# A change to a kernel

A Trainium2 kernel in raw Bass. Each change is traced through the code before it is run; then its result is given, and at the end why.

## The inputs

From the reference program:

~~~python
D_MODEL = 1024
BATCH = 1
SEQ = 2048
DEPTH = 1
CTX_LEN = 256
GRID_W = 64
F32 = jnp.float32
EPS = 1e-6
N_MOD = 6
D_MIX = D_MODEL
D_LRU = D_MIX // 2
LRU_BLOCKS = 8
LRU_BLOCK_DIM = D_LRU // LRU_BLOCKS
CONV_W = 4
LRU_C = 8.0
D_RET = D_MIX - D_LRU
RET_HEADS = 4
RET_HEAD_DIM = D_RET // RET_HEADS
RET_CHUNK = 128
ROPE_BASE = 10000.0
N_EXPERTS = 64
TOP_K = 6
N_GROUPS = 8
TOP_GROUPS = 4
D_EXPERT = D_MODEL // 4
D_SHARED = D_EXPERT
ROUTE_SCALE = 2.5
MOE_BLOCK = 128
kernel_name = "hybrid_lru_retention_moe_dit_block"
_drawn_inputs = setup_inputs
def setup_inputs(seed: int = 0) -> dict:
    key = jax.random.key(seed)
    ks = jax.random.split(key, 28)
    def nrm(k, shape, scale):
        return jax.random.normal(k, shape, F32) * scale
    u = jax.random.uniform(ks[15], (DEPTH, 2, D_LRU), F32, minval=0.9, maxval=0.999)
    s = u ** (1.0 / LRU_C)
    return {
        'x': nrm(ks[0], (BATCH, SEQ, D_MODEL), 1.0),
        'c': nrm(ks[1], (BATCH, D_MODEL), 1.0),
        'ctx': nrm(ks[2], (BATCH, CTX_LEN, D_MODEL), 1.0),
        'c_ctx': nrm(ks[3], (D_MODEL,), 1.0),
        'w_mod': nrm(ks[4], (DEPTH, D_MODEL, N_MOD * D_MODEL), D_MODEL ** -0.5),
        'b_mod': nrm(ks[5], (DEPTH, N_MOD * D_MODEL), 0.01),
        'norm_mix': 1.0 + nrm(ks[6], (DEPTH, D_MODEL), 0.01),
        'norm_ffn': 1.0 + nrm(ks[7], (DEPTH, D_MODEL), 0.01),
        'w_in': nrm(ks[8], (DEPTH, D_MODEL, 2 * D_LRU + 4 * D_RET), D_MODEL ** -0.5),
        'conv_w': nrm(ks[9], (DEPTH, CONV_W, D_LRU), CONV_W ** -0.5),
        'conv_b': nrm(ks[10], (DEPTH, D_LRU), 0.01),
        'lru_w_rec': nrm(ks[11], (DEPTH, 2, LRU_BLOCKS, LRU_BLOCK_DIM, LRU_BLOCK_DIM), LRU_BLOCK_DIM ** -0.5),
        'lru_b_rec': nrm(ks[12], (DEPTH, 2, D_LRU), 0.01),
        'lru_w_in': nrm(ks[13], (DEPTH, 2, LRU_BLOCKS, LRU_BLOCK_DIM, LRU_BLOCK_DIM), LRU_BLOCK_DIM ** -0.5),
        'lru_b_in': nrm(ks[14], (DEPTH, 2, D_LRU), 0.01),
        'lru_lambda': jnp.log(s) - jnp.log1p(-s),
        'w_out': nrm(ks[16], (DEPTH, D_MIX, D_MODEL), D_MIX ** -0.5),
        'w_router': nrm(ks[17], (DEPTH, D_MODEL, N_EXPERTS), D_MODEL ** -0.5),
        'b_router': nrm(ks[18], (DEPTH, N_EXPERTS), 0.01),
        'w_exp_gate': nrm(ks[19], (DEPTH, N_EXPERTS, D_MODEL, D_EXPERT), D_MODEL ** -0.5),
        'w_exp_up': nrm(ks[20], (DEPTH, N_EXPERTS, D_MODEL, D_EXPERT), D_MODEL ** -0.5),
        'w_exp_down': nrm(ks[21], (DEPTH, N_EXPERTS, D_EXPERT, D_MODEL), D_EXPERT ** -0.5),
        'w_sh_gate': nrm(ks[22], (DEPTH, D_MODEL, D_SHARED), D_MODEL ** -0.5),
        'w_sh_up': nrm(ks[23], (DEPTH, D_MODEL, D_SHARED), D_MODEL ** -0.5),
        'w_sh_down': nrm(ks[24], (DEPTH, D_SHARED, D_MODEL), D_SHARED ** -0.5),
        'norm_final': 1.0 + nrm(ks[25], (D_MODEL,), 0.01),
    }
def setup_inputs(seed=0):
    import zlib
    import numpy as np
    out = dict(_drawn_inputs(seed))
    spreads = {}
    factors = {'lru_b_rec': 6.16, 'lru_b_in': 4.414, 'norm_final': 5.312}
    for name, (base, spread) in spreads.items():
        noise = np.random.default_rng([zlib.crc32(name.encode()), seed]).standard_normal(out[name].shape)
        drawn = base * np.exp(spread * noise) if base else spread * noise
        out[name] = __import__('jax').numpy.asarray(drawn.astype(out[name].dtype))
    for name, factor in factors.items():
        out[name] = (out[name] * factor).astype(out[name].dtype)
    return out
~~~

## The kernel

This version passes the check below. Parts that the changes do not touch are left out, as marked.

~~~python
from contextlib import ExitStack
import numpy as np
import concourse.bass as bass
from concourse import mybir
F32 = mybir.dt.float32
F32R = mybir.dt.float32r
I32 = mybir.dt.int32
U32 = mybir.dt.uint32
ALU = mybir.AluOpType
ACT = mybir.ActivationFunctionType
AX = mybir.AxisListType
P = 128
D = 1024
KC = D // P
SEQ = 2048
CTX = 256
NT = SEQ // P
NC = CTX // P
GT = 4
NG = NT // GT
HEADS = 4
DH = 128
HD = HEADS * DH
D_LRU = 512
NCT = D_LRU // P
# ... lines 26 to 29 left out
D_EXP = 256
EPS = 1e-6
ROUTE_SCALE = 2.5
# ... lines 33 to 40 left out
    def __init__(self, eng, sem, base=0):
        self.eng, self.sem, self.base, self.n = eng, sem, base, 0
    def of(self, instruction, next_apart=False):
        self.n += 1
        instruction.then_inc(self.sem, 1)
        self.eng.wait_ge(self.sem, self.base + self.n)
        if next_apart:
            self.eng.nop(nofuse=True)
def wait_apart(eng, semaphore, value):
    if not isinstance(value, int) or value > 0:
        eng.wait_ge(semaphore, value)
        eng.nop(nofuse=True)
def clear(nc, semaphores):
    with nc.Block() as block:
        @block.gpsimd
        def _(pool):
# ... lines 57 to 73 left out
def places(steps, held):
    last = [-1] * len(held)
    count = [0] * len(held)
    at, loads = [], {}
    for s, (_, _, tile) in enumerate(steps):
# ... lines 79 to 89 left out
def front(nc, for_dma, io, mod_d, hx_d, xa_d, ga_d, kr_d, rec_d, yl_d, h2_d, sum_d, list_d, sf, ident):
    N_HEAD, N_REST = 4, 8
    HALF = KC // 2
# ... lines 93 to 96 left out
    before = [0] + [NCT + i * 2 * NCT for i in range(NG)]
# ... lines 98 to 102 left out
        first = sum(turns[i][:c])
        return range(first, first + turns[i][c]) if i + 1 < n_groups else range(0)
    def summed(i, c):
        first = 0 if i == 0 else (i - 1) * sum(sums) + sum(sums[:c])
# ... lines 107 to 110 left out
    def loads(i, j):
# ... lines 112 to 114 left out
    S = passes()
# ... lines 116 to 135 left out
    def stored_out(s):
        p, n, _ = S[s]
# ... lines 138 to 140 left out
    with ExitStack() as ctx:
        def sb(name, shape, dt=F32, held_by=ctx):
            return held_by.enter_context(nc.sbuf_tensor(name, shape, dt))
        def sem(name):
            return ctx.enter_context(nc.semaphore(name))
        def dma_sem(name):
            return for_dma.enter_context(nc.semaphore(name))
# ... lines 148 to 151 left out
        with ExitStack() as first:
# ... lines 153 to 166 left out
            scale = sb("scale", [P, KC, 2], held_by=first)
# ... lines 168 to 214 left out
        x_loaded = [[dma_sem(f"x_loaded{p}{j}") for j in range(GT)] for p in range(2)]
        tanh_done, silu_own, silu_done, mm_done = sem("tanh_done"), sem("silu_own"), sem("silu_done"), sem("mm_done")
        row_done, col_done = sem("row_done"), sem("col_done")
        scale_own, scale_done, consts_set = sem("scale_own"), sem("scale_done"), sem("consts_set")
        sq_done, rstd_own, rstd_done, z_done, t_done = (sem(n) for n in "sq_done rstd_own rstd_done z_done t_done".split())
# ... lines 220 to 239 left out
        sf_done, sbd_done, state_done, zeroed = sem("sf_done"), sem("sbd_done"), sem("state_done"), sem("sb_zeroed")
# ... lines 241 to 243 left out
        a_done, tl_done, a2_done, s2_done, beta_done = (sem(n) for n in "a_done tl_done a2_done s2_done beta_done".split())
# ... lines 245 to 262 left out
        def o_free(eng, s):
            if s >= 2:
                p, n, _ = S[s - 2]
# ... lines 266 to 276 left out
        def _(sp):
# ... lines 278 to 320 left out
            def store_y(c):
                sp.wait_ge(y_done, c + 1)
                dst = yl_d.rearrange("m p (c t) -> c p m t", c=NCT)[c]
                sp.dma_start(dst, yg[:].rearrange("p (m t) -> p m t", t=P)).then_inc(y_stored, 16)
            for i, c in steps():
# ... lines 326 to 336 left out
                if c < tiles[i]:
                    sp.wait_ge(lo_done, (i + 1) * KC)
                    dst = hx_d[first_tile[i] + c].rearrange("p a n -> p (a n)")
# ... lines 340 to 428 left out
        def _(pool):
# ... lines 430 to 440 left out
            def load_rest(q):
# ... lines 442 to 445 left out
                src = io["w_mod_rest"][q // 2, :, q % 2 * HALF * 512:(q % 2 + 1) * HALF * 512]
# ... lines 447 to 529 left out
        def _(act):
# ... lines 531 to 589 left out
            def gate_tanh(i, ns):
                c, d = i // 2, i % 2
                for n in ns:
# ... lines 593 to 600 left out
                    act.activation((tr, ti)[n % 2][:, lo:hi], ps_g[:, k % 4, 0:hi - lo], ACT.Tanh,
                                   bias=hbias[:, c, d, n % 2:n % 2 + 1], scale=0.5).then_inc(gt_done, 1)
# ... lines 603 to 654 left out
        def _(dve):
# ... lines 656 to 739 left out
            def row(b):
# ... lines 741 to 857 left out
            for s, (p, n, tile) in enumerate(S):
                if s == 1:
                    settled(dve)
                if p in (0, 2):
# ... lines 862 to 868 left out
                    else:
                        dve.wait_ge(rope_loaded[x % 2], (x // 2 + 1) * 16)
                        done = kr_done if p == 0 else qr_done
# ... lines 872 to 896 left out
        def _(pe):
# ... lines 898 to 963 left out
            def free(s):
                if s < 2:
                    pe.wait_ge(ga_done, n_ga(n_groups - 1, chunks[NG] - 2 + s) + 1)
                else:
                    p, n, _ = S[s - 2]
# ... lines 969 to 1014 left out
            for s, (p, n, tile) in enumerate(S):
# ... lines 1016 to 1022 left out
                if unit(s, 0) is not None:
                    gates(unit(s, 0), range(0, GATES // 2))
# ... lines 1025 to 1031 stand in the diff
        def sem(name):
            return ctx.enter_context(nc.semaphore(name))
        self.br = sb("b_router_s", [P, N_EXP])
# ... lines 1035 to 1039 left out
        self.th = sb("tanh_s", [P, N_EXP])
        self.s = sb("s_r", [P, N_EXP])
        self.sbias = sb("s_biased", [P, N_EXP])
# ... lines 1043 to 1048 left out
        self.gm = sb("group_mask", [P, N_GROUPS])
        self.gb = sb("group_low", [P, N_GROUPS])
# ... lines 1051 to 1053 left out
        self.sel = sb("sel", [P, TOP_K])
        self.ssum = sb("sel_sum", [P, 1])
        self.slot = sb("slot_f", [P, TOP_K])
# ... lines 1057 to 1069 stand in the diff
        eng.wait_ge(semaphore, value)
def half(n, par):
# ... lines 1072 to 1080 stand in the diff
    tops.of(dve.tensor_tensor(R.gs[:], R.gt[:, :, 0], R.gt[:, :, 1], ALU.add), next_apart=True)
    tops.of(dve.max(R.m8[:], R.gs[:]), next_apart=True)
    tops.of(dve.max_index(R.i8[:], R.m8[:], R.gs[:]))
    tops.of(dve.tensor_copy(R.f8[:], R.i8[:]))
    four = [P, N_GROUPS, TOP_GROUPS]
# ... lines 1086 to 1096 stand in the diff
    each = [P, TOP_K, N_EXP]
    tops.of(dve.tensor_tensor(R.eq6[:, b], R.iota[:, None, :].broadcast_to(each),
                              R.f8[:, 0:TOP_K, None].broadcast_to(each), ALU.is_equal))
    wait_over_zero(dve, R.rank_done, t)
    dve.tensor_reduce(R.chosen[:], R.eq6[:, b].rearrange("p j e -> p e j"), AX.X, ALU.add).then_inc(R.chosen_done, 1)
    tops.of(dve.tensor_tensor(R.prod[:], R.eq6[:, b], R.s[:, None, :].broadcast_to(each), ALU.mult))
# ... lines 1103 to 1111 stand in the diff
    for i in range(2):
        last = pe.matmul(ps[:, i * N_EXP:(i + 1) * N_EXP], R.order[:, i], R.chosen[:], start=True, stop=True)
    last.then_inc(R.rank_done, 1)
def place(dve, R, t, b, ps):
    slots = Count(dve, R.slot_own, t * 3)
    dve.wait_ge(R.rank_done, t + 1)
# ... lines 1118 to 1133 left out
def mixer_out(nc, for_dma, io, mod_d, hx_d, rec_d, yl_d, h2_d, h2t_d, sum_d, list_d, sf, ident, R, pre, pre_loaded):
    with ExitStack() as ctx:
        def sb(name, shape, dt=F32):
            return ctx.enter_context(nc.sbuf_tensor(name, shape, dt))
        semaphores = []
        def sem(name, held_by=ctx):
            semaphores.append(held_by.enter_context(nc.semaphore(name)))
            return semaphores[-1]
        def dma_sem(name):
            return sem(name, for_dma)
        wo = [sb("w_out_hi", [P, KC, D]), sb("w_out_lo", [P, KC, D])]
        wr = sb("w_router_s", [P, KC, N_EXP])
        dmat = sb("dmat_s", [P, HD])
        xi = sb("xi_s", [P, 2, HD])
        gc = sb("gc_m", [P, HEADS])
        g1 = sb("g1_row", [P, D])
# ... lines 1150 to 1155 stand in the diff
        yl = [sb("yl_hi", [P, 2, NCT * P]), sb("yl_lo", [P, 2, NCT * P])]
        q_t = sb("q_t", [P, HD])
        qf_t = sb("qf_t", [P, HD])
        qb_t = sb("qb_t", [P, HD])
        at = sb("scores_t", [P, HD])
        sfs = sb("sf_m", [P, 2, HD])
        sfd = sb("sf_decayed", [P, HD])
# ... lines 1163 to 1167 left out
        x1 = sb("x1", [P, 2, D])
# ... lines 1169 to 1176 left out
        ps_u = ctx.enter_context(nc.psum_tensor("ps_u", [P, 2, 512], F32))
        ps_t = ctx.enter_context(nc.psum_tensor("ps_tr", [P, 2, 512], F32))
        ps_q = ctx.enter_context(nc.psum_tensor("ps_qt", [P, 512], F32))
        ps_y = ctx.enter_context(nc.psum_tensor("ps_yt", [P, 512], F32))
        c_loaded = dma_sem("m_c_loaded")
        wo_loaded = [dma_sem(f"wo_loaded{k}") for k in range(4)]
        rec_loaded = [dma_sem("rec_loaded0"), dma_sem("rec_loaded1")]
# ... lines 1184 to 1201 stand in the diff
            for n in range(-1, 5):
                step(n, n % 2)
# ... lines 1204 to 1208 left out
        def wo_raw(k):
            return (x1, h2)[k % 4 // 2][:, k % 2]
        def on(n, lag):
            return not isinstance(n, int) or 0 <= n - lag < NT
        def wait(eng, semaphore, value):
            if not isinstance(value, int) or value > 0:
                eng.wait_ge(semaphore, value)
        def row(t):
            return bass.ds(t, 1)
        @block.sync
        def _(sp):
            def step(n, par):
                if on(n, -1):
                    wait_apart(sp, o_done, n)
                    wait_apart(sp, y_done, n)
                    if not isinstance(n, int) or n >= 1:
                        wait_apart(sp, sf_done, n + 1)
                    src = rec_d[row(n + 1)].rearrange("a p n -> (a p) n")
                    sp.dma_start(rec[:, 1 - par], src).then_inc(rec_loaded[1 - par], 16)
                if on(n, 2):
                    sp.wait_ge(h2_done, n - 1)
                    sp.dma_start(h2_d[bass.ds((n - 2) * P, P)], h2[:, par]).then_inc(h2_stored[par], 16)
                    sp.wait_ge(ht_copied, (n - 1) * 2)
# ... lines 1232 to 1245 stand in the diff
                             (R.order[:].rearrange("p d n -> p (d n)"), io["order"]), (R.iota[:], io["iota"]),
                             (R.kcol[:], io["kcol"]), (R.token[:], io["token"]), (R.carry[:], io["list_base"]),
# ... lines 1248 to 1257 stand in the diff
            step(0, 0)
            for k in range(4, KC):
                sp.wait_ge(wo_lo, k - 3)
                sp.dma_start(wo_raw(k), io["w_out"][:, k]).then_inc(wo_loaded[k - 4], 16)
            for n in range(1, 3):
                step(n, n % 2)
            sp.dma_start(pre[:].rearrange("p a (c n) -> p (a c) n", n=512),
                         io["experts"][0, 0:8].rearrange("c p n -> p c n")).then_inc(pre_loaded, 16)
# ... lines 1266 to 1272 left out
                sp.wait_ge(h2_stored[b], 16 * NT // 2)
                sp.wait_ge(x1_stored[b], 16 * NT // 2)
# ... lines 1275 to 1282 stand in the diff
                    wait(pool, o_done, n)
                    pool.tensor_tensor(qb_t[:], q_t[:], xi[:, 1], ALU.mult).then_inc(qb_done, 1)
                    wait(pool, sf_done, n + 1)
# ... lines 1286 to 1291 stand in the diff
                    t = n - 2
                    wait(pool, h2s_done, t - 1)
                    wait_apart(pool, sqx_done, t + 1)
                    pool.tensor_scalar(rstd[:, par:par + 1], ssq[:, par:par + 1], 1.0 / D, EPS,
                                       ALU.mult, ALU.add).then_inc(rstd_own, 1)
                    pool.wait_ge(rstd_own, t + 1)
                    pool.tensor_tensor(rstd[:, par:par + 1], rstd[:, par:par + 1], mhalf[:], ALU.pow).then_inc(rstd_done, 1)
                    pool.wait_ge(h2s_done, t + 1)
                    pool.tensor_tensor(h2[:, par], h2[:, par], b2[:], ALU.add).then_inc(h2_done, 1)
                if on(n, 4):
                    enlist(pool, R, n - 4, par, list_d)
                if on(n, 0):
                    wait(pool, y_done, n)
                    wait_apart(pool, sqo_done, (n + 1) * HEADS)
# ... lines 1306 to 1316 stand in the diff
            def step(n, par):
# ... lines 1318 to 1324 stand in the diff
                    act.wait_ge(yt_done, n)
# ... lines 1326 to 1332 stand in the diff
                    wait(act, rstd_done, n - 3)
                    act.activation(sq_x[:], x1[:, par], ACT.Square, accum_out=ssq[:, par:par + 1]).then_inc(sqx_done, 1)
                if on(n, 0):
                    act.wait_ge(x_loaded[par], (half(n, par) + 1) * 32)
                    wait(act, u1_done, n - 1)
                    act.activation(yl[0][:, par].bitcast(F32R), yl_raw[:, par], ACT.Copy).then_inc(yl_hi, 1)
                if on(n, 2):
                    for b in range(2):
                        act.wait_ge(ht_done, (n - 2) * 2 + b + 1)
                        wait(act, r_done, n - 2)
                        wait(act, ht_stored, (n - 2) * 16)
                        act.activation(h2_t[:, b * 4:(b + 1) * 4].rearrange("p k t -> p (k t)"), ps_t[:, b],
                                       ACT.Copy).then_inc(ht_copied, 1)
                if on(n, 0):
                    act.wait_ge(o_done, n + 1)
                    wait(act, rh_done, n)
                    wait(act, sqo_done, n * HEADS)
# ... lines 1350 to 1373 stand in the diff
                    dve.tensor_tensor(y_t[1][:].bitcast(F32R), ps_y[:], y_t[0][:], ALU.subtract).then_inc(yt_lo, 1)
# ... lines 1375 to 1384 stand in the diff
                    t = n - 2
                    dve.wait_ge(rstd_done, t + 1)
                    wait(dve, h2_stored[par], half(t, par) * 16)
                    wait(dve, ht_done, (t - 1) * 2)
                    dve.scalar_tensor_tensor(h2[:, par], x1[:, par], rstd[:, par:par + 1], a2[:],
                                             ALU.mult, ALU.mult).then_inc(h2s_done, 1)
                if on(n, 4):
                    place(dve, R, n - 4, par, ps_q)
                if on(n, 3):
                    choose(dve, R, n - 3, 1 - par)
                if on(n, 1):
                    t, b = n - 1, 1 - par
# ... lines 1397 to 1406 stand in the diff
                    for h in range(HEADS):
                        e = slice(h * DH, (h + 1) * DH)
                        last = dve.scalar_tensor_tensor(y[:, e], ps_o[:, e], rh[:, h:h + 1],
                                                        rec[:, par, 5 * HD + h * DH:5 * HD + (h + 1) * DH], ALU.mult, ALU.mult)
                    last.then_inc(y_done, 1)
                if isinstance(n, int) and n == NT + 1:
                    place(dve, R, NT - 2, 1 - par, ps_q)
                if isinstance(n, int) and n == 0:
                    for k in range(KC):
                        dve.wait_ge(wo_hi, k + 1)
                        dve.tensor_tensor(wo[1][:, k].bitcast(F32R), wo_raw(k), wo[0][:, k], ALU.subtract).then_inc(wo_lo, 1)
# ... lines 1418 to 1422 left out
        def _(pe):
            def out_products(i, x, first, start, stop):
                for p, (a, b) in enumerate(((0, 0), (0, 1), (1, 0))):
                    for k in range(NCT):
                        last = pe.matmul(ps_u[:, i], x[a][:, k * P:(k + 1) * P].bitcast(F32R),
# ... lines 1428 to 1430 left out
            pe.wait_ge(c_loaded, 16 * N_CONST)
            def step(n, par):
                q = 1 - par
# ... lines 1434 to 1439 stand in the diff
                                            ident[:])
                    last.then_inc(qt_done, 1)
                if on(n, 1):
# ... lines 1443 to 1452 stand in the diff
                    pe.wait_ge(y_done, n)
                    wait(pe, yt_lo, n - 1)
# ... lines 1455 to 1457 left out
                if on(n, 0):
                    pe.wait_ge(qt_copied, n + 1)
                    wait(pe, th_done, n - 2)
                    for h in range(HEADS):
                        e = slice(h * DH, (h + 1) * DH)
# ... lines 1463 to 1469 stand in the diff
                if on(n, 1):
                    pe.wait_ge(yt_lo, n)
                    for i, u_done in enumerate((u0_done, u1_done)):
                        out_products(i, y_t, NCT, False, True).then_inc(u_done, 1)
                if on(n, 2):
                    pe.wait_ge(h2_done, n - 1)
                    for i in range(2):
                        wait(pe, ht_copied, (n - 3) * 2 + i + 1)
# ... lines 1478 to 1543 left out
    both = []
# ... lines 1545 to 1551 left out
def constants():
# ... lines 1553 to 1571 left out
    xi = np.exp(np.stack([(i + 1)[None] * g[:, None], (128 - i)[None] * g[:, None]]))
    out["xi"] = np.repeat(xi.reshape(1, -1), P, 0).astype(np.float32)
    return out
def experts(nc, for_dma, io, mod_d, h2_d, h2t_d, sum_d, list_d, ident, R, pre, pre_loaded, blocks_row, ends_row):
    RING = 2
    WE = KC * 2 * D_EXP
    WD = D_EXP // P * D
    W = WE + WD
    CHUNK = 1024
    N_GU, N_D = WE // CHUNK, WD // CHUNK
    STAGES = WE // D
    with ExitStack() as ctx:
        def sb(name, shape, dt=F32):
            return ctx.enter_context(nc.sbuf_tensor(name, shape, dt))
        semaphores = []
        def sem(name, held_by=ctx):
            semaphores.append(held_by.enter_context(nc.semaphore(name)))
            return semaphores[-1]
        def dma_sem(name):
            return sem(name, for_dma)
        w_raw = sb("w_exp", [P, RING * W])
# ... lines 1593 to 1598 left out
        th = sb("tanh_e", [P, 2, D_EXP])
# ... lines 1600 to 1609 left out
        ps_h = ctx.enter_context(nc.psum_tensor("ps_h", [P, 2, 512], F32))
        ps_x = ctx.enter_context(nc.psum_tensor("ps_x", [P, 2, 512], F32))
# ... lines 1612 to 1619 stand in the diff
        gathered = [dma_sem("gathered0"), dma_sem("gathered1")]
        g2_loaded = dma_sem("g2_loaded")
        xt_done, xt_hi, xt_lo, h_done, th_done, hs_own, hg_done = (
            sem(n) for n in "ext_done ext_hi ext_lo eh_done eth_done ehs_own ehg_done".split())
        ht_done, ht_hi, ht_lo, d_done, y_done = (sem(n) for n in "eht_done eht_hi eht_lo ed_done ey_done".split())
        gu_hi, gu_lo, wd_hi, wd_lo = (sem(n) for n in "gu_hi gu_lo wd_hi wd_lo".split())
        tab_own, bcol_done, brow_done, rows_done = sem("tab_own"), sem("bcol_done"), sem("brow_done"), sem("rows_done")
# ... lines 1627 to 1633 left out
        def iterations(eng, step, after=lambda k: None):
# ... lines 1635 to 1644 left out
        def wait(eng, semaphore, value):
            if not isinstance(value, int) or value > 0:
                eng.wait_ge(semaphore, value)
# ... lines 1648 to 1658 left out
        def at_change(eng, at, split, pieces):
# ... lines 1660 to 1665 left out
            with eng.If(first):
                for i in pieces:
                    split(e, i)
        def piece(e, i):
            return bass.ds(e % RING * W + i * CHUNK, CHUNK)
        def raw(e, i):
            if isinstance(e, int) and e == 0 and i < N_GU:
                return pre[:, i]
# ... lines 1674 to 1713 stand in the diff
                    load_free(r * RING + i, i)
            for e in range(NE // RING * RING, NE):
                load_free(e, e % RING)
        @block.gpsimd
        def _(pool):
            pool.memset(ones[:], 1.0).then_inc(rows_done, 1)
            def split(e, i):
                pool.wait_ge(wd_hi, e * N_D + i - N_GU + 1)
                pool.tensor_tensor(w[1][:, piece(e, i)].bitcast(F32R), raw(e, i), w[0][:, piece(e, i)],
                                   ALU.subtract).then_inc(wd_lo, 1)
# ... lines 1724 to 1783 left out
            pool.wait_ge(take_loaded[0], (n + 2) * 16)
# ... lines 1785 to 1800 stand in the diff
                wait(act, h_done, k - 1)
# ... lines 1802 to 1804 left out
            def copy_xt(k, par):
                if isinstance(k, int) and k < NT:
# ... lines 1807 to 1842 left out
        def _(dve):
            own = Count(dve, hs_own)
            def split(e, i):
                dve.wait_ge(gu_hi, e * N_GU + i + 1)
                dve.tensor_tensor(w[1][:, piece(e, i)].bitcast(F32R), raw(e, i), w[0][:, piece(e, i)],
                                  ALU.subtract).then_inc(gu_lo, 1)
            def copy_xt(k, par):
                wait(dve, h_done, k - 1)
                for b in range(2):
                    c = slice(b * 512, (b + 1) * 512)
                    dve.wait_ge(xt_hi, k * 2 + 1 + b)
                    src = stage(k)[:, c] if isinstance(k, int) and k < NT else ps_x[:, b]
# ... lines 1855 to 1942 left out
        def _(pe):
# ... lines 1944 to 2009 left out
def final(nc, for_dma, io, sum_d, out):
    with ExitStack() as ctx:
        def sb(name, shape, dt=F32):
            return ctx.enter_context(nc.sbuf_tensor(name, shape, dt))
        semaphores = []
        def sem(name, held_by=ctx):
            semaphores.append(held_by.enter_context(nc.semaphore(name)))
            return semaphores[-1]
        def dma_sem(name):
            return sem(name, for_dma)
# ... lines 2020 to 2026 left out
        half_set, sq_done, r_own, r_done, o_done = (
            sem(n) for n in "halff_set sqf_done rf_own rf_done of_done".split())
        x_loaded = [dma_sem(f"xf_loaded{t}") for t in range(NT)]
# ... lines 2030 to 2033 left out
        def _(sp):
# ... lines 2035 to 2043 left out
        def _(act):
# ... lines 2045 to 2050 left out
        def _(pool):
# ... lines 2052 to 2060 left out
        def _(dve):
# ... lines 2062 to 2065 left out
def build(nc, io, out):
    def dram(name, shape, dt=F32):
        return nc.dram_tensor(name, shape, dt).ap()
    mod_d = dram("mod_d", (1, 4 * D))
# ... lines 2070 to 2079 left out
    with ExitStack() as for_dma, ExitStack() as ctx:
        ident = ctx.enter_context(nc.sbuf_tensor("ident", [P, P], F32))
        sf = ctx.enter_context(nc.sbuf_tensor("sf_ctx", [P, HD], F32))
        front(nc, for_dma, io, mod_d, hx_d, xa_d, ga_d, kr_d, rec_d, yl_d, h2_d, sum_d, list_d, sf, ident)
        blocks_row = ctx.enter_context(nc.sbuf_tensor("blocks_row", [1, 2, 2 * P], I32))
        ends_row = ctx.enter_context(nc.sbuf_tensor("ends_row", [1, NE + 1], I32))
        with ExitStack() as routing:
            R = Routing(nc, routing, for_dma)
            pre = routing.enter_context(nc.sbuf_tensor("w_shared_raw", [P, 4, D], F32))
            pre_loaded = for_dma.enter_context(nc.semaphore("pre_loaded"))
# ... lines 2090 to 2092 left out
def kernel(**inputs):
# ... lines 2094 to 2096 left out
    arrays, io = {}, {}
    for name, a in layout(inputs).items():
        a = np.ascontiguousarray(a)
        arrays["in_" + name] = a
        io[name] = nc.dram_tensor("in_" + name, a.shape, mybir.dt.from_np(a.dtype), kind="ExternalInput").ap()
# ... lines 2102 to 2105 left out
~~~

## The check

Each version is built for the chip and then run in the instruction-level simulator with its race detector on. The run must end, and the outputs must be finite and agree with the reference within bounds. A version can fail by a data race, a semaphore race, a deadlock, NaN or inf, wrong values, a read of memory that it has not written, or a refusal by the build. The simulator fills memory that was never written with NaN and refuses most reads of bytes that still belong to an earlier tile.

## Change 1, to the kernel above

~~~diff
--- before.py
+++ after.py
@@ -1025,7 +1025,7 @@
                 if unit(s, 1) is not None:
                     gates(unit(s, 1), range(GATES // 2, GATES))
 class Routing:
-    N_TOP = 21
+    N_TOP = 18
     def __init__(self, nc, ctx, for_dma):
         def sb(name, shape, dt=F32):
             return ctx.enter_context(nc.sbuf_tensor(name, shape, dt))
@@ -1057,13 +1057,14 @@
         self.slot64 = sb("slot64", [P, N_EXP])
         self.slot_u = sb("slot_u", [P, 2, TOP_K], U32)
         self.entry = sb("entry", [P, 2, TOP_K, 2], U32)
+        self.s_done = sem("s_r_done")
         self.th_done, self.top_own, self.chosen_done, self.listed_ids, self.rank_done = (
             sem(n) for n in "th_done top_own chosen_done listed_ids rank_done".split())
         self.slot_own, self.slot_done, self.entry_done, self.carry_done = (
             sem(n) for n in "slot_own slot_done entry_done carry_done".split())
         self.listed = [for_dma.enter_context(nc.semaphore(f"listed{i}")) for i in range(2)]
     def semaphores(self):
-        return [self.th_done, self.top_own, self.chosen_done, self.listed_ids, self.rank_done, self.slot_own,
+        return [self.s_done, self.th_done, self.top_own, self.chosen_done, self.listed_ids, self.rank_done, self.slot_own,
                 self.slot_done, self.entry_done, self.carry_done, *self.listed]
 def wait_over_zero(eng, semaphore, value):
     if not isinstance(value, int) or value > 0:
@@ -1072,9 +1073,8 @@
     return (n - par) // 2
 def choose(dve, R, t, b):
     tops = Count(dve, R.top_own, t * R.N_TOP)
-    dve.wait_ge(R.th_done, t + 1)
-    tops.of(dve.tensor_scalar(R.s[:], R.th[:], 0.5, 0.5, ALU.mult, ALU.add))
-    tops.of(dve.tensor_tensor(R.sbias[:], R.s[:], R.br[:], ALU.add), next_apart=True)
+    dve.wait_ge(R.s_done, t + 1)
+    tops.of(dve.scalar_tensor_tensor(R.sbias[:], R.th[:], 0.5, R.br[:], ALU.mult, ALU.add), next_apart=True)
     for g in range(N_GROUPS):
         last = dve.max(R.gt[:, g], R.sbias[:, g * 8:(g + 1) * 8])
     tops.of(last)
@@ -1086,11 +1086,10 @@
     tops.of(dve.tensor_tensor(R.eq4[:], R.iota[:, 0:N_GROUPS, None].broadcast_to(four),
                               R.f8[:, None, 0:TOP_GROUPS].broadcast_to(four), ALU.is_equal))
     tops.of(dve.tensor_reduce(R.gm[:], R.eq4[:], AX.X, ALU.add))
-    tops.of(dve.tensor_scalar(R.gb[:], R.gm[:], -1.0, 1e30, ALU.add, ALU.mult))
+    tops.of(dve.tensor_scalar(R.gb[:], R.gm[:], 2e30, -1e30, ALU.mult, ALU.add))
     by_group = R.sbias[:].rearrange("p (g e) -> p g e", g=N_GROUPS)
     wide = [P, N_GROUPS, N_EXP // N_GROUPS]
-    tops.of(dve.tensor_tensor(by_group, by_group, R.gm[:, :, None].broadcast_to(wide), ALU.mult))
-    tops.of(dve.tensor_tensor(by_group, by_group, R.gb[:, :, None].broadcast_to(wide), ALU.add), next_apart=True)
+    tops.of(dve.tensor_tensor(by_group, by_group, R.gb[:, :, None].broadcast_to(wide), ALU.min), next_apart=True)
     tops.of(dve.max(R.m8[:], R.sbias[:]), next_apart=True)
     tops.of(dve.max_index(R.i8[:], R.m8[:], R.sbias[:]))
     tops.of(dve.tensor_copy(R.f8[:], R.i8[:]))
@@ -1103,9 +1102,9 @@
     tops.of(dve.tensor_reduce(R.sel[:], R.prod[:], AX.X, ALU.add))
     tops.of(dve.tensor_reduce(R.ssum[:], R.sel[:], AX.X, ALU.add))
     tops.of(dve.reciprocal(R.ssum[:], R.ssum[:]))
-    tops.of(dve.tensor_scalar(R.sel[:], R.sel[:], R.ssum[:], ROUTE_SCALE, ALU.mult, ALU.mult))
     wait_over_zero(dve, R.listed[b], half(t, b) * 16 * TOP_K)
-    dve.tensor_copy(R.entry[:, b, :, 1].bitcast(F32), R.sel[:]).then_inc(R.entry_done, 1)
+    dve.tensor_scalar(R.entry[:, b, :, 1].bitcast(F32), R.sel[:], R.ssum[:], ROUTE_SCALE,
+                      ALU.mult, ALU.mult).then_inc(R.entry_done, 1)
     assert tops.n == R.N_TOP
 def rank(pe, R, t, ps):
     pe.wait_ge(R.chosen_done, t + 1)
@@ -1150,6 +1149,7 @@
         a2 = sb("a2_row", [P, D])
         b2 = sb("b2_row", [P, D])
         mhalf = sb("mhalf_m", [P, 1])
+        phalf = sb("phalf_m", [P, 1])
         rec = sb("rec_m", [P, 2, 6 * HD])
         x = sb("x_m", [P, 2, D])
         yl_raw = sb("yl_m", [P, 2, NCT * P])
@@ -1184,18 +1184,19 @@
         x_loaded = [dma_sem("xm_loaded0"), dma_sem("xm_loaded1")]
         (wo_hi, wo_lo, yl_hi, yl_lo, yt_lo, qt_done, qt_copied, qf_done, qb_done, s_done, at_done,
          o_done, sfd_done, sf_done, sqo_done, rh_own, rh_done, y_own, y_done, yt_done, yt_copied, u0_done, u1_done,
-         x1m_done, x1_done, sqx_done, rstd_own, rstd_done, h2s_done, h2_done, ht_done, ht_copied, r_done) = (
+         x1_done, sqx_done, rstd_own, rstd_done, h2s_done, h2_done, ht_done, ht_copied, r_done) = (
             sem(n) for n in "wo_hi wo_lo yl_hi yl_lo yt_lo qt_done qt_copied qf_done qb_done "
             "s_done at_done o_done sfd_done sf_done sqo_done rh_own rh_done y_own y_done yt_done yt_copied u0_done "
-            "u1_done x1m_done x1_done sqx_done rstdm_own rstdm_done h2s_done h2_done ht_done ht_copied r_done".split())
-        consts_set, a2_done = sem("consts_set"), sem("a2_done")
+            "u1_done x1_done sqx_done rstdm_own rstdm_done h2s_done h2_done ht_done ht_copied r_done".split())
+        consts_set, a2_done, wo_scaled, br_done = sem("consts_set"), sem("a2_done"), sem("wo_scaled"), sem("br_done")
+        g1_loaded = dma_sem("g1_loaded")
         h2_stored = [dma_sem("h2_stored0"), dma_sem("h2_stored1")]
         x1_stored = [dma_sem("x1_stored0"), dma_sem("x1_stored1")]
         ht_stored = dma_sem("h2t_stored")
         th_done, entry_done, carry_done, rank_done = R.th_done, R.entry_done, R.carry_done, R.rank_done
         th = R.th
         rows_loaded = dma_sem("m_rows_loaded")
-        N_CONST, N_ROWS = 10, 4
+        N_CONST, N_ROWS = 10, 3
         clear(nc, semaphores + R.semaphores())
         block = ctx.enter_context(nc.Block())
         def iterations(eng, step):
@@ -1232,14 +1233,13 @@
                     dst = h2t_d[row(n - 2)].rearrange("a p n -> (a p) n")
                     sp.dma_start(dst, h2_t[:].rearrange("p k t -> p (k t)")).then_inc(ht_stored, 16)
                 if on(n, -1):
-                    wait(sp, x1_done, n)
-                    wait(sp, u1_done, n)
+                    wait(sp, x1_done, n * 2)
                     src = io["xt"][row(n + 1 + NC)].rearrange("a p n -> (a p) n")
                     sp.dma_start(x[:, 1 - par], src).then_inc(x_loaded[1 - par], 16)
                     src = yl_d[row(n + 1)].rearrange("a p n -> (a p) n")
                     sp.dma_start(yl_raw[:, 1 - par], src).then_inc(x_loaded[1 - par], 16)
                 if on(n, 1):
-                    wait_apart(sp, x1_done, n)
+                    wait_apart(sp, x1_done, n * 2)
                     sp.dma_start(sum_d[bass.ds((n - 1) * P, P)], x1[:, 1 - par]).then_inc(x1_stored[1 - par], 16)
             step(-1, 1)
             for dst, src in ((dmat[:], io["dmat"]), (xi[:].rearrange("p d n -> p (d n)"), io["xi"]), (gc[:], io["gc"]),
@@ -1248,10 +1248,10 @@
                              (wr[:].rearrange("p k n -> p (k n)"), io["w_router"]),
                              (R.br[:], io["b_router"].broadcast_to([P, N_EXP]))):
                 sp.dma_start(dst, src).then_inc(c_loaded, 16)
+            sp.dma_start(g1[:], mod_d[0:1, 0 * D:1 * D].broadcast_to([P, D])).then_inc(g1_loaded, 16)
             for k in range(4):
                 sp.dma_start(wo_raw(k), io["w_out"][:, k]).then_inc(wo_loaded[k], 16)
-            for dst, src in ((g1[:], mod_d[0:1, 0 * D:1 * D].broadcast_to([P, D])),
-                             (b2[:], mod_d[0:1, 1 * D:2 * D].broadcast_to([P, D])),
+            for dst, src in ((b2[:], mod_d[0:1, 1 * D:2 * D].broadcast_to([P, D])),
                              (a2[:], mod_d[0:1, 2 * D:3 * D].broadcast_to([P, D])),
                              (gain[:], io["gain_ffn"].broadcast_to([P, D]))):
                 sp.dma_start(dst, src).then_inc(rows_loaded, 16)
@@ -1275,8 +1275,15 @@
         @block.gpsimd
         def _(pool):
             pool.memset(mhalf[:], -0.5).then_inc(consts_set, 1)
+            pool.memset(phalf[:], 0.5).then_inc(consts_set, 1)
             pool.wait_ge(c_loaded, 16 * N_CONST)
-            pool.wait_ge(consts_set, 1)
+            pool.wait_ge(consts_set, 2)
+            pool.wait_ge(g1_loaded, 16)
+            def scale_wo(k):
+                pool.wait_ge(wo_loaded[k % 4], (k // 4 + 1) * 16)
+                pool.tensor_tensor(wo_raw(k), wo_raw(k), g1[:], ALU.mult).then_inc(wo_scaled, 1)
+            for k in range(NCT):
+                scale_wo(k)
             def step(n, par):
                 if on(n, 0):
                     pool.wait_ge(qt_copied, n + 1)
@@ -1286,6 +1293,9 @@
                     pool.tensor_tensor(sfd[:].rearrange("p (h e) -> p h e", h=HEADS),
                                        sfs[:, par].rearrange("p (h e) -> p h e", h=HEADS),
                                        gc[:, :, None].broadcast_to([P, HEADS, DH]), ALU.mult).then_inc(sfd_done, 1)
+                    pool.wait_ge(sfd_done, n + 1)
+                    pool.wait_ge(rec_loaded[par], (half(n, par) + 1) * 16)
+                    pool.tensor_tensor(sfs[:, 1 - par], sfd[:], rec[:, par, 2 * HD:3 * HD], ALU.add).then_inc(sf_done, 1)
                 if isinstance(n, int) and n == 1:
                     pool.wait_ge(rows_loaded, 16 * N_ROWS)
                 if on(n, 2):
@@ -1306,11 +1316,9 @@
                     pool.tensor_scalar(rh[:], ms[:], 4.0 / DH, 4.0 * EPS, ALU.mult, ALU.add).then_inc(rh_own, 1)
                     pool.wait_ge(rh_own, n + 1)
                     pool.tensor_tensor(rh[:], rh[:], mhalf[:].broadcast_to([P, HEADS]), ALU.pow).then_inc(rh_done, 1)
-                if on(n, 1):
-                    t, b = n - 1, 1 - par
-                    pool.wait_ge(x_loaded[b], (half(t, b) + 1) * 32)
-                    pool.wait_ge(x1m_done, (t + 1) * 2)
-                    pool.tensor_tensor(x1[:, b], x1[:, b], x[:, b], ALU.add).then_inc(x1_done, 1)
+                if isinstance(n, int) and n == 0:
+                    for k in range(NCT, KC):
+                        scale_wo(k)
             iterations(pool, step)
         @block.scalar
         def _(act):
@@ -1318,7 +1326,6 @@
                 if on(n, 0):
                     act.wait_ge(qt_done, n + 1)
                     wait(act, o_done, n)
-                    wait(act, qf_done, n)
                     wait(act, qb_done, n)
                     act.activation(q_t[:], ps_q[:], ACT.Copy).then_inc(qt_copied, 1)
                 if on(n, 1):
@@ -1326,7 +1333,7 @@
                     wait(act, u1_done, n - 1)
                     act.activation(y_t[0][:].bitcast(F32R), ps_y[:], ACT.Copy).then_inc(yt_copied, 1)
                 if on(n, 2):
-                    act.wait_ge(x1_done, n - 1)
+                    act.wait_ge(x1_done, (n - 1) * 2)
                     if isinstance(n, int) and n == 2:
                         act.wait_ge(a2_done, 1)
                     wait(act, sqx_done, n - 2)
@@ -1350,24 +1357,30 @@
                     for h in range(HEADS):
                         act.activation(sq_o[:, h], ps_o[:, h * DH:(h + 1) * DH], ACT.Square,
                                        accum_out=ms[:, h:h + 1]).then_inc(sqo_done, 1)
+                if isinstance(n, int) and n == 2:
+                    act.wait_ge(consts_set, 2)
                 if on(n, 2):
                     act.wait_ge(r_done, n - 1)
                     wait(act, entry_done, n - 2)
                     act.activation(th[:], ps_s[:, 0:N_EXP], ACT.Tanh, scale=0.5).then_inc(th_done, 1)
+                    act.wait_ge(th_done, n - 1)
+                    act.activation(R.s[:], th[:], ACT.Identity, bias=phalf[:], scale=0.5).then_inc(R.s_done, 1)
                 if isinstance(n, int) and n == 0:
                     for k in range(KC):
-                        act.wait_ge(wo_loaded[k % 4], (k // 4 + 1) * 16)
+                        act.wait_ge(wo_scaled, k + 1)
                         act.activation(wo[0][:, k].bitcast(F32R), wo_raw(k), ACT.Copy).then_inc(wo_hi, 1)
             iterations(act, step)
         @block.vector
         def _(dve):
             dve.wait_ge(c_loaded, 16 * N_CONST)
             dve.tensor_copy(sfs[:, 0], sf[:]).then_inc(sf_done, 1)
+            dve.tensor_scalar(R.br[:], R.br[:], 0.5, None, ALU.add).then_inc(br_done, 1)
+            dve.wait_ge(br_done, 1)
             def step(n, par):
                 if on(n, 0):
-                    dve.wait_ge(qt_copied, n + 1)
+                    dve.wait_ge(qt_done, n + 1)
                     wait(dve, o_done, n)
-                    dve.tensor_tensor(qf_t[:], q_t[:], xi[:, 0], ALU.mult).then_inc(qf_done, 1)
+                    dve.tensor_tensor(qf_t[:], ps_q[:], xi[:, 0], ALU.mult).then_inc(qf_done, 1)
                 if on(n, 1):
                     dve.wait_ge(yt_copied, n)
                     wait(dve, u1_done, n - 1)
@@ -1375,10 +1388,6 @@
                 if on(n, 0):
                     dve.wait_ge(s_done, n + 1)
                     dve.tensor_tensor(at[:], ps_s[:], dmat[:], ALU.mult).then_inc(at_done, 1)
-                    dve.wait_ge(sfd_done, n + 1)
-                    dve.wait_ge(rec_loaded[par], (half(n, par) + 1) * 16)
-                    wait(dve, o_done, n)
-                    dve.tensor_tensor(sfs[:, 1 - par], sfd[:], rec[:, par, 2 * HD:3 * HD], ALU.add).then_inc(sf_done, 1)
                     dve.wait_ge(yl_hi, n + 1)
                     dve.tensor_tensor(yl[1][:, par].bitcast(F32R), yl_raw[:, par], yl[0][:, par], ALU.subtract).then_inc(yl_lo, 1)
                 if on(n, 2):
@@ -1397,10 +1406,11 @@
                     wait(dve, x1_stored[b], half(t, b) * 16)
                     wait(dve, sqx_done, t - 1)
                     wait(dve, h2s_done, t - 1)
+                    dve.wait_ge(x_loaded[b], (half(t, b) + 1) * 32)
                     for i, u_done in enumerate((u0_done, u1_done)):
                         c = slice(i * 512, (i + 1) * 512)
                         dve.wait_ge(u_done, t + 1)
-                        dve.tensor_tensor(x1[:, b, c], ps_u[:, i], g1[:, c], ALU.mult).then_inc(x1m_done, 1)
+                        dve.tensor_tensor(x1[:, b, c], ps_u[:, i], x[:, b, c], ALU.add).then_inc(x1_done, 1)
                 if on(n, 0):
                     dve.wait_ge(rh_done, n + 1)
                     wait(dve, yt_done, n)
@@ -1434,6 +1444,7 @@
                 if on(n, 0):
                     pe.wait_ge(rec_loaded[par], (half(n, par) + 1) * 16)
                     wait(pe, qt_copied, n)
+                    wait(pe, qf_done, n)
                     wait(pe, carry_done, n - 4)
                     for h in range(HEADS):
                         last = pe.transpose(ps_q[:, h * DH:(h + 1) * DH], rec[:, par, 4 * HD + h * DH:4 * HD + (h + 1) * DH],
@@ -1443,10 +1454,11 @@
                     if isinstance(n, int) and n == 1:
                         pe.wait_ge(wo_lo, NCT)
                     pe.wait_ge(yl_lo, n)
-                    wait(pe, x1m_done, (n - 2) * 2 + 1)
+                    wait(pe, x1_done, (n - 2) * 2 + 1)
                     out_products(0, [t[:, q] for t in yl], 0, True, False)
                 if on(n, 4):
                     pe.wait_ge(qt_copied, min(n + 1, NT) if isinstance(n, int) else n + 1)
+                    pe.wait_ge(qf_done, min(n + 1, NT) if isinstance(n, int) else n + 1)
                     wait(pe, carry_done, n - 4)
                     rank(pe, R, n - 4, ps_q)
                 if on(n, 1):
@@ -1463,7 +1475,7 @@
                         last = pe.matmul(ps_s[:, e], rec[:, par, e], q_t[:, e], start=True, stop=True)
                     last.then_inc(s_done, 1)
                 if on(n, 1):
-                    wait(pe, x1m_done, (n - 2) * 2 + 2)
+                    wait(pe, x1_done, (n - 2) * 2 + 2)
                     out_products(1, [t[:, q] for t in yl], 0, True, False)
                     if isinstance(n, int) and n == 1:
                         pe.wait_ge(wo_lo, KC)
@@ -1612,8 +1624,7 @@
         ps_y = ctx.enter_context(nc.psum_tensor("ps_y", [P, 2, 512], F32))
         ps_t = ctx.enter_context(nc.psum_tensor("ps_ht", [P, 512], F32))
         ps_r = ctx.enter_context(nc.psum_tensor("ps_rank", [P, 512], F32))
-        gu_loaded = [dma_sem(f"gu_loaded{i}") for i in range(RING)]
-        wd_loaded = [dma_sem(f"wd_loaded{i}") for i in range(RING)]
+        w_loaded = [[dma_sem(f"w_loaded{i}_{p}") for p in range(N_GU + N_D)] for i in range(RING)]
         xs_loaded = [dma_sem(f"xs_loaded{i}") for i in range(STAGES)]
         take_loaded = [dma_sem("take_loaded0"), dma_sem("take_loaded1")]
         give_loaded = [dma_sem("give_loaded0"), dma_sem("give_loaded1")]
@@ -1674,40 +1685,46 @@
             return w_raw[:, piece(e, i)]
         def stage(k):
             return w_raw[:, k % STAGES * D:(k % STAGES + 1) * D]
-        def loaded(eng, e, loads):
-            for i in range(RING):
-                wait(eng, loads[i], (e + RING - i) // RING * 16)
+        def loaded(eng, e, i):
+            for slot in range(RING):
+                n = (e + RING - slot) // RING if slot or i >= N_GU else e // RING
+                wait(eng, w_loaded[slot][i], n * 16)
         def slots(eng, k):
             first = eng.value_load(blocks_row[0:1, 1, bass.ds(k, 1)], min_val=0, max_val=LIST * NE // P + TAIL - 1)
             return list_d[bass.ds(first * P, P)]
         @block.sync
         def _(sp):
-            def load(e, slot, first, size, done):
-                src = io["experts"][bass.ds(e, 1), first // 512:(first + size) // 512].rearrange("a c p n -> (a p) c n")
-                to = slot * W + first
-                sp.dma_start(w_raw[:, to:to + size].rearrange("p (c n) -> p c n", n=512), src).then_inc(done[slot], 16)
+            def load(row, slot, i):
+                src = io["experts"][bass.ds(row, 1), i * 2:i * 2 + 2].rearrange("a c p n -> (a p) c n")
+                to = slot * W + i * CHUNK
+                sp.dma_start(w_raw[:, to:to + CHUNK].rearrange("p (c n) -> p c n", n=512), src).then_inc(w_loaded[slot][i], 16)
             def load_shared(k):
                 sp.dma_start(stage(k), h2t_d[k]).then_inc(xs_loaded[k % STAGES], 16)
             def load_free(e, slot):
-                sp.wait_ge(gu_lo, (e - RING + 1) * N_GU)
-                load(e, slot, 0, WE, gu_loaded)
-                sp.wait_ge(wd_lo, (e - RING + 1) * N_D)
-                load(e, slot, WE, WD, wd_loaded)
+                for i in range(N_GU):
+                    sp.wait_ge(gu_lo, (e - RING) * N_GU + i + 1)
+                    load(e, slot, i)
+                for i in range(N_D):
+                    sp.wait_ge(wd_lo, (e - RING) * N_D + i + 1)
+                    load(e, slot, N_GU + i)
             for k in range(2):
                 load_shared(k)
-            load(0, 0, WE, WD, wd_loaded)
+            for i in range(N_GU, N_GU + N_D):
+                load(0, 0, i)
             sp.dma_start(g2[:], mod_d[0:1, 3 * D:4 * D].broadcast_to([P, D])).then_inc(g2_loaded, 16)
             for k in range(2, STAGES):
                 load_shared(k)
-            load(1, 1, 0, WE, gu_loaded)
-            load(1, 1, WE, WD, wd_loaded)
+            for i in range(N_GU + N_D):
+                load(1, 1, i)
             for k in range(STAGES, NT):
                 sp.wait_ge(xt_lo, (k - STAGES + 1) * 2)
                 load_shared(k)
             sp.wait_ge(xt_lo, NT * 2)
-            load(2, 0, 0, WE, gu_loaded)
+            for i in range(N_GU):
+                load(2, 0, i)
             sp.wait_ge(wd_lo, N_D)
-            load(2, 0, WE, WD, wd_loaded)
+            for i in range(N_GU, N_GU + N_D):
+                load(2, 0, i)
             load_free(3, 1)
             with sp.Fori(2, NE // RING) as r:
                 for i in range(RING):
@@ -1785,16 +1802,14 @@
         @block.scalar
         def _(act):
             def split_gu(e, i):
-                if i == 0:
-                    if isinstance(e, int) and e == 0:
+                if isinstance(e, int) and e == 0:
+                    if i == 0:
                         act.wait_ge(pre_loaded, 16)
-                    else:
-                        act.wait_ge(gu_loaded[0], e // RING * 16)
-                        act.wait_ge(gu_loaded[1], (e + 1) // RING * 16)
+                else:
+                    loaded(act, e, i)
                 act.activation(w[0][:, piece(e, i)].bitcast(F32R), raw(e, i), ACT.Copy).then_inc(gu_hi, 1)
             def split_d(e, i):
-                if i == N_GU:
-                    loaded(act, e, wd_loaded)
+                loaded(act, e, i)
                 act.activation(w[0][:, piece(e, i)].bitcast(F32R), raw(e, i), ACT.Copy).then_inc(wd_hi, 1)
             def copy_shared(k, par):
                 act.wait_ge(xs_loaded[k % STAGES], (k // STAGES + 1) * 16)
~~~

### Trace

1. The hunks in order.
- `Routing`: `N_TOP` 21 to 18; new semaphore `s_done`, listed for the clear.
- `choose`: `R.s` leaves DVE; `sbias` comes from `R.th` and `R.br`; the two mask operations become one `min`; the weight goes straight into `R.entry`.
- Mixer setup: `phalf`, `wo_scaled`, `br_done`, `g1_loaded`; `x1m_done` removed; `N_ROWS` 3.
- SP: x and `sum_d` waits use `x1_done` at two per tile; g1 loads earlier.
- Pool: scales `wo_raw` by g1, takes the `sfs` update, drops the x1 addition.
- ACT: `qf_done` wait removed; computes `R.s`; waits on `wo_scaled`.
- DVE: `R.br` gains 0.5; `qf_t` reads `ps_q`; x1 is `ps_u + x`.
- PE: `qf_done` waits, `x1_done` in place of `x1m_done`.
- Experts: `w_loaded[slot][piece]` replaces `gu_loaded` and `wd_loaded`.

2. `N_TOP`. Counted operations lost: the `R.s` tensor_scalar, one of the two mask operations, and the `R.sel` scale. 21 - 3 = 18, so the assert and the base `t * R.N_TOP` agree.

3. Routing values. `sbias = 0.5*th + (br + 0.5)` equals the old `s + br` up to rounding. `gb = gm*2e30 - 1e30` is about 1e30 for a chosen group and -1e30 otherwise. The `min` keeps the 32 entries of the chosen groups; the top eight come from them. `R.br` is changed in place after `c_loaded` reaches 160, and `br_done` is awaited. The weight is `sel * (1/ssum) * 2.5` in one operation; the reciprocal is awaited through `tops`, and the `listed[b]` wait still precedes the write.

4. Can ACT overwrite `R.s` or `R.th` while DVE reads them? At ACT step n the tile is t = n-2, behind `wait(act, entry_done, n - 2)`, meaning choose(t-1) has finished; its `prod` read was already awaited. At n=3 the value is 1, from choose(0) in DVE step 3. RAW: ACT waits `th_done >= n-1`, writes `R.s`, increments `s_done`, and DVE waits t+1. `phalf` has its two memsets behind `consts_set >= 2` at n=2, before first use. The bias is a [P,1] SBUF operand, legal for ACTIVATE. Closed.

5. Folding g1 into w_out. `wo_raw(k)` is [P, D] with output columns along the free axis, and g1 is broadcast along partitions, so (y W) g1 = y (W g1). Chain for k=0: `wo_loaded[0] >= 16`, pool scale, `wo_scaled` 1, ACT hi, `wo_hi` 1, DVE lo, `wo_lo` 1, SP reload of k=4, `wo_loaded[0]` 32, scale(4). Each reuse is behind `wo_lo`, hence behind the pool and ACT accesses too.

6. Does the chain deadlock? Pool does k=4..7 at the end of its step 0, after `rh_done`. ACT issues its `Square` operations before its `wo_scaled` loop; DVE forms y from `rh_done` before its `wo_hi` loop. SP step(0,0) needs nothing positive in its printed waits, so SP reaches the reloads. Pool's last step-0 wait is thus served by DVE `wo_lo` 1, which needs only scale(0). No cycle.

7. x1. For t=0, DVE waits `x_loaded[0] >= 32`, u0, u1, and increments `x1_done` to 2. ACT at n=2 waits 2; SP stores at n=1 with 2. At n=7, t=6: 14 increments, and the SP wait n*2 is 14. PE waits (n-2)*2+1 and +2, the old `x1m_done` values. SP's x reload at n waits 2n, covering tile n-1's read of x and, through `u1_done`, the `yl_raw` splits. `rows_loaded` now receives three DMAs, matching `N_ROWS`.

8. The `sfs` update on Pool. Write of `sfs[:, 1-par]` at n against PE's read at n-1: `wait(pool, o_done, n)` stands earlier in the same pool step. `sfd_done >= n+1` gives RAW. `sf_done` has increment 1 from DVE; Pool's first comes after its own wait for 1, so they are ordered. SP reloads `rec[:, 1-par]` after `sf_done >= n+1`, which is the update of n-1. PE's wait before reading `sfs` is among left-out lines.

9. `ps_q`. ACT: `act.wait_ge(qt_done, n + 1)` then a copy from `ps_q`. DVE: `dve.wait_ge(qt_done, n + 1)` then `dve.tensor_tensor(qf_t[:], ps_q[:], xi[:, 0], ALU.mult)`. Is anything between them? Formerly DVE waited `qt_copied`; now no line orders the two reads, and both cover one whole bank. The Trainium skill's "PSUM — Partial Sum Buffer" states that any two engines on one bank and quadrant at once collide, reads against reads included, and that readers mostly get wrong data. On silicon this is a real hazard at every tile. By bytes there is no conflict: both only read. Whether this simulator raises it depends on whether its bank check covers two reads; the Trainium skill does not say.

10. Writes into `ps_q` against the new reader. Transposes at n wait `qf_done >= n`; rank(n-4) waits `min(n+1, NT)`; `place` reads are covered by `carry_done`. `qf_t` itself is rewritten only after `o_done >= n`. ACT's dropped `qf_done` wait guarded `q_t`, which DVE no longer reads; Pool and PE readers remain covered by `qb_done` and `o_done`. One PSUM tensor input on VectorE is legal.

11. Expert loads. WE = 4096, WD = 2048, so `N_GU` = 4 and `N_D` = 2. Piece i starts at i*1024 and source chunk 2i, as before. Slot-0 gate pieces count e//2, since expert 0 uses `pre`; slot 1 counts (e+1)//2; slot-0 down pieces (e+2)//2. For e=2, i=0: slot 0 needs 16, slot 1 needs 16: both loaded. For e=3: slot 1 needs 32, supplied by `load_free(3,1)`, whose waits are `gu_lo >= 5..8` and `wd_lo >= 3,4`. These are exactly expert 1's pieces. In the loop, (e-2)*4+i+1 marks the same piece of the previous tenant. Expert 2 loads wait `xt_lo >= 32` before overwriting the stages.

12. Semaphores held to the end grow by 8 in experts and 1 in the mixer. The total cannot be formed from the printed lines. SBUF growth is one [P,1] tile.

13. Weighing. Apart from what rests on left-out lines, all byte-level orders, counts and values close. The riskiest access is the unordered pair of reads on `ps_q`. PE's `qf_done` waits close every write against it, but nothing closes read against read. If the detector counts two reads of a bank as a conflict, the run fails as B at the first tile; a detector of conflicting byte accesses lets it through. The forecast leans to a pass, with that one fault as the main reservation.

Verdict before the run: it passes the check (chance of passing: 64 in 100).

### Result

The version failed with a data race.

~~~text
PsumBankConflict: PSUM bank conflict (core 0): Activation READ(ps_qt) and the earlier DVE READ(ps_qt) both use PSUM bank 6, partitions 0-31, and nothing orders them: the earlier instruction is DVE instruction #484 and engine Activation is only synchronized with DVE instructions through #481.
Prior Instruction I-7565 : DVE TensorTensor wait:S[qt_done]>=1 out=[dt.float32@qf_t_set:[[512, 128], [1, 512]]] in=[dt.float32@ps_qt_set:[[512, 128], [1, 512]], dt.float32@xi_s_set:[[1024, 128], [1, 512]]] op=AluOpType.mult  update:S[qf_done]++1
Current Instruction I-7229 : ACT Activation wait:S[qt_done]>=1 out=[dt.float32@q_t_set:[[512, 128], [1, 512]]] in=[dt.float32@ps_qt_set:[[512, 128], [1, 512]], 0, 1, 0] func=ActivationFunctionType.Copy  update:S[qt_copied]++1
~~~

## Trying a fix

Step 9 found it: the DVE multiply into `qf_t` (#484) and the ACT copy into `q_t` both wait only `qt_done` >= 1, then read `ps_qt`, bank 6. A repair that keeps both reads of `ps_q` must order them; `qt_copied` on DVE does, leaving Pool and PE's `q_t` first.

~~~diff
--- before.py
+++ after.py
@@ -1379,5 +1379,5 @@
             def step(n, par):
                 if on(n, 0):
-                    dve.wait_ge(qt_done, n + 1)
+                    dve.wait_ge(qt_copied, n + 1)
                     wait(dve, o_done, n)
                     dve.tensor_tensor(qf_t[:], ps_q[:], xi[:, 0], ALU.mult).then_inc(qf_done, 1)
~~~

ACT's copy increments `qt_copied` on completion, so DVE's read of tile n follows it. PE's transposes wait `qf_done` before tile n+1, so the next ACT read follows DVE's. The wait stood here before the change and `qt_copied` needs nothing from DVE's tile n, so no cycle arises. Counts and space stay the same. The risk is a later fault, in the routing or expert loads, that this stop hid. Chance of passing: 87 in 100.

The patched version passed the check.

The run confirms that the order between the two reads was the fault the check stopped at, and that the check finds no second one behind it; the patched version was not run on a chip. The patch cures the fault. It gives up the overlap of DVE's multiply with ACT's copy, and keeps the direct read of `ps_q` and the rest of the change. An ACT wait for `qf_done` >= n + 1 before its copy would order the reads too.

## Why change 1 failed

The deciding rule is in the message and in the Trainium skill's PSUM page: two engines may not access one bank and quadrant at once, reads against reads included. Before the change DVE multiplied from `q_t` in SBUF, so ACT alone read `ps_q` there. A chip would be exposed whenever the reads overlap.

The trace in hindsight. Step 9 reached the exact pair, "no line orders the two reads, and both cover one whole bank", and cited the rule that covers it. It then set "By bytes there is no conflict: both only read" against that rule and left the checker's behaviour open. The cited bank rule does not look at bytes or at write against read. That rule, with the two identical `qt_done` waits, was reason enough to call the version incorrect before the run.

Step 13 repeated the error. It weighed "byte-level orders" first, called the `ps_q` pair the riskiest access and still leaned to a pass, though the pair is unordered at every tile. Step 10 correctly closed PE's writes through `qf_done`, but that wait orders neither reader after the other within a tile.

The counts in steps 2, 7, 8 and 11 stand when recounted. Step 6 took the first reload for the last: Pool's scaling of k=4 rests on `wo_lo` 1 and scale(0), but that of k=7 rests on `wo_lo` 4 and scale(3). Pool scales k=0 to 3 before its steps, so its "No cycle" still holds, and the patched version ran to its end. Step 4 gave `phalf` two memsets; it has one, and the other that `consts_set >= 2` counts is that of `mhalf`.

To carry over. When a change moves an engine's read from an SBUF copy to the PSUM tile that another engine also reads, check that a semaphore orders the two readers. Two waits on the same producer order neither, and unordered reads by two engines on one bank and quadrant are a conflict, as is any other unordered pair of accesses by two engines there, whichever bytes they touch.
